# A change to a kernel

A Trainium2 kernel in raw Bass. Each change is traced through the code before it is run; then its result is given, and at the end why.

## The inputs

From the reference program:

~~~python
D_MODEL = 1024
BATCH = 1
SEQ = 1024
DEPTH = 1
DEC_BATCH = 1
DEC_SEQ = 32
PAST_LEN = 128
CHUNK = 64
Q_BLOCK = 128
RMS_EPS = 1e-6
NEG_INF = -1e30
MLA_HEADS = 8
QK_NOPE = 64
QK_ROPE = 32
QK_DIM = QK_NOPE + QK_ROPE
V_DIM = 64
Q_LORA = 256
KV_LORA = 128
ROPE_BASE = 10000.0
ATTN_SCALE = QK_DIM ** -0.5
RWKV_HEADS = 8
RWKV_HEAD = 64
RWKV_DIM = RWKV_HEADS * RWKV_HEAD
W_LORA = 64
A_LORA = 64
G_LORA = 128
LN_X_EPS = 64e-5
N_BRANCH = 2
BRANCH_DIM = 512
MLA_COLS = Q_LORA + KV_LORA + QK_ROPE
RWKV_COLS = 3 * RWKV_DIM + W_LORA + A_LORA + G_LORA
GATE_COLS = N_BRANCH * D_MODEL
IN_COLS = MLA_COLS + RWKV_COLS + GATE_COLS
N_GROUPS = 4
EXPERTS_PER_GROUP = 8
N_EXPERTS = N_GROUPS * EXPERTS_PER_GROUP
EXPERT_FF = 256
TOP_K = 2
MOE_BLOCK = 128
kernel_name = "hybrid_mla_rwkv7_hiermoe_stream_step"
~~~

The reference program's inputs, by name, type and shape:

~~~text
x_prompt: float32 [1, 1024, 1024]
x_sample: float32 [1, 32, 1024]
cache_kv_latent: float32 [1, 1, 128, 128]
cache_k_rope: float32 [1, 1, 128, 32]
state_wkv: float32 [1, 1, 8, 64, 64]
state_shift: float32 [1, 1, 1, 1792]
norm_mix_g: float32 [1, 1024]
w_in: float32 [1, 1024, 4256]
q_norm_g: float32 [1, 256]
w_uq: float32 [1, 256, 8, 96]
kv_norm_g: float32 [1, 128]
w_ukv: float32 [1, 128, 8, 128]
q_head_norm_g: float32 [1, 96]
k_head_norm_g: float32 [1, 96]
rwkv_mu: float32 [1, 1792]
rwkv_w0: float32 [1, 512]
rwkv_w2: float32 [1, 64, 512]
rwkv_a0: float32 [1, 512]
rwkv_a2: float32 [1, 64, 512]
rwkv_g2: float32 [1, 128, 512]
rwkv_k_k: float32 [1, 512]
rwkv_k_a: float32 [1, 512]
rwkv_r_k: float32 [1, 8, 64]
rwkv_lnx_g: float32 [1, 512]
rwkv_lnx_b: float32 [1, 512]
w_out: float32 [1, 2, 512, 1024]
norm_ffn_g: float32 [1, 1024]
w_router_group: float32 [1, 1024, 4]
b_router_group: float32 [1, 4]
w_router_expert: float32 [1, 1024, 4, 8]
b_router_expert: float32 [1, 4, 8]
w_expert_gate: float32 [1, 32, 1024, 256]
w_expert_up: float32 [1, 32, 1024, 256]
w_expert_down: float32 [1, 32, 256, 1024]
~~~

## The kernel

This version passes the check below. Parts that the changes do not touch are left out, as marked.

~~~python
import math
from contextlib import ExitStack
import concourse.bass as bass
from concourse import mybir
F32 = mybir.dt.float32
I32 = mybir.dt.int32
U32 = mybir.dt.uint32
ALU = mybir.AluOpType
ACT = mybir.ActivationFunctionType
AX = mybir.AxisListType.X
P = 128
D = 1024
DC = D // P
SEQ, DEC, PAST = 1024, 32, 128
NPT = SEQ // P
NT = NPT + 1
PAST_TILE = NT
# ... lines 18 to 79 left out
def inputs_stage(nc, io, early, held, block):
    HK = H * QK // 2
    with ExitStack() as c:
# ... lines 83 to 250 left out
        def _(dve):
# ... lines 252 to 270 left out
            def shifted(t):
# ... lines 272 to 278 left out
                elif t == NT - 2:
# ... lines 280 to 360 left out
        def _(act):
# ... lines 362 to 364 left out
            def root(t):
                act.wait_ge(r_ms, t + 1)
                act.activation(rs[:, t:t + 1], rs[:, t:t + 1], ACT.Sqrt).then_inc(r_root, 1)
# ... lines 368 to 415 left out
            root(0)
# ... lines 417 to 422 left out
            root(1)
            for t in range(NT):
# ... lines 425 to 428 left out
                if t + 2 < NT:
                    square(t + 2)
                    root(t + 2)
# ... lines 432 to 516 left out
def mixing(nc, io, early, held, inputs, hand_over, block):
    LEVELS = (2, 4, 8, 16, 32, 64)
    NL = len(LEVELS)
    TURNED = sum(2 * w <= 32 for w in LEVELS)
    UNITS, UW = 4, 512
    ITEMS = UNITS * NT
    LAST = NT - 1
    levels_of = lambda t: NL if t < LAST else sum(w < DEC for w in LEVELS)
    there = lambda t: 0 <= t < NT
    with ExitStack() as c:
# ... lines 527 to 543 left out
        BLOCKS_IN_TURN = [(h, g) for j in range(H // 2) for h in (j, j + H // 2) for g in range(2)]
        wa2, g2, ident, vecs, ln, same_head, causal, first, merge_mask, state_given = (early["consts"][n] for n in (
            "wa2 g2 ident vecs ln same_head causal first merge_mask state_given").split())
        w0, a0, k_k, k_a, r_k = (vecs[:, ZT + PAIRS * n:ZT + PAIRS * (n + 1)] for n in range(5))
        wg = [early["wg"][0], sb("wg1", [P, DC, UW])]
        hT = [early["hT"][0], sb("hT1", [P, DC, P])]
        hT_tail = sb("hT_tail", [P, DC, DEC])
        logits = [sb(f"logits{j}", [P, UW]) for j in range(2)]
        zms = early["zm"]
        la = sb("la", [P, P])
        sg = sb("sg", [P, P])
        kk = sb("kk", [P, PAIRS, P])
        kn = sb("kn", [P, PAIRS, P])
        sig = sb("sig", [P, PAIRS, P])
        av = sb("av", [P, PAIRS, P])
        cs = sb("cs", [P, PAIRS, P])
        csm = sig
        one = sb("one", [P, P])
        bias = sb("bias", [P, 2])
        eW = [sb(f"eW{m}", [P, PAIRS, P]) for m in range(3)]
        wc = [sb(f"wc{j}", [P, PAIRS]) for j in range(3)]
        k2 = sb("k2", [P, PAIRS, P])
        art = [sb(f"art{j}", [P, PAIRS, 2 * P]) for j in range(2)]
        bt = sb("bt", [P, PAIRS, P])
        kt = sb("kt", [P, PAIRS, P])
        rkk = kn
        tok = [sb(f"tok{j}", [P, 3, RD]) for j in range(2)]
        bon = [sb(f"bon{j}", [P, H]) for j in range(2)]
        gs = [sb(f"gs{j}", [P, RD]) for j in range(3)]
        M = [sb(f"M{j}", [P, H, 2, 2 * P]) for j in range(2)]
        T = sb("T", [P, H, HALF_T])
        U = [sb(f"U{j}", [P, H, HALF_T]) for j in range(2)]
        U_left = sb("U_left", [P, H, HALF_T])
        U_right = sb("U_right", [P, H, HALF_T])
        ident64 = sb("ident64", [P, HALF_T])
        L = [sb(f"L{i}", [P, H, Q if i < 2 else HALF_T]) for i in range(4)]
        low_of = lambda i: L[i % 2] if i < TURNED else L[i - 2]
        X = sb("X", [P, RD])
        W = sb("W", [P, RD])
        S = [sb(f"S{j}", [P, PAIRS, P]) for j in range(2)]
        grown = sb("grown", [P, PAIRS, P])
        y = sb("y", [P, H, RH])
        normed = sb("normed", [P, RD])
        bonus = sb("bonus", [P, RD])
        st = sb("st", [P, 2, H])
        (set_done, lora_in, kk_sq, lora_done, gate_done, gate_copied, kk_ready, w_sig, a_sig, nn_ready, nn_root,
         cs_ready, e_ready, inverse_ready, feats_ready, v_turned, v_copied, rows_done, rows_copied, bon_done, bon_copied, wc_ready,
         gram_done, gram_copied, T_ready, U_ready, low_done, low_copied, merge_done, merged, x_done, x_copied, w_done, w_copied,
         y_done, y_copied, d_done, s_ready, var_ready, var_root, out_ready, ob_stored, state_out, state_stored,
         logits_done, logits_copied, bonus_ready, lower_copied, U_begun, no_logits, tail_in, y_scaled, pool_step, dve_step) = (sem(n) for n in (
             "set_done lora_in kk_sq lora_done gate_done gate_copied kk_ready w_sig a_sig nn_ready nn_root "
             "cs_ready e_ready inverse_ready feats_ready v_turned v_copied rows_done rows_copied bon_done bon_copied wc_ready "
             "gram_done gram_copied T_ready U_ready low_done low_copied merge_done merged x_done x_copied w_done w_copied "
             "y_done y_copied d_done s_ready var_ready var_root out_ready ob_stored state_out state_stored "
             "logits_done logits_copied bonus_ready lower_copied U_begun no_logits tail_in y_scaled pool_step dve_step").split())
        logits_stored = [sem("logits_stored0"), sem("logits_stored1")]
        zm_in, hT_in, wg_in = ([early[f"{n}0"], sem(f"{n}1")] for n in ("zm_in", "hT_in", "wg_in"))
        consts_in = early["consts_in"]
        next_ones = hand_over()
        CONSTS = 11
        def after(eng, sem, n):
            if n > 0:
# ... lines 606 to 612 stand in the diff
        item_of = lambda f: f + f // LAST
        QUADS = [slice(DEC * n, DEC * n + DEC) for n in range(P // DEC)]
        FOLDED = UW // len(QUADS)
# ... lines 616 to 622 stand in the diff
        @block.sync
        def _(sp):
            def load_hT(f):
                if f >= UNITS * LAST:
                    return
                if f >= 2:
                    sp.wait_ge(logits_done, item_of(f - 2) + 1)
                sp.dma_start(hT[f % 2][:], io["hT_d"][f % LAST]).then_inc(hT_in[f % 2], 16)
            def load_wg(u):
                after(sp, logits_done, (u - 1) * NT)
                col = u % 2 * D + u // 2 * UW
                sp.dma_start(wg[u % 2][:], io["w_gates"][:, :, col:col + UW]).then_inc(wg_in[u % 2], 16)
            def load_zm(n):
                after(sp, bon_done, n - 1)
                after(sp, v_turned, n - 1)
                sp.dma_start(zms[n % 2][:], io["zm_d"][n]).then_inc(zm_in[n % 2], 16)
            def store_logits(q):
                sp.wait_ge(logits_copied, q + 1)
                if tile_of(q) < LAST:
                    sp.dma_start(io["gate_d"][tile_of(q), :, unit_of(q), :], logits[q % 2][:]).then_inc(logits_stored[q % 2], 16)
                    return
                for n, rows in enumerate(QUADS):
                    sp.dma_start(io["gate_d"][LAST, 0:DEC, unit_of(q), n * FOLDED:(n + 1) * FOLDED],
                                 logits[q % 2][rows, 0:FOLDED]).then_inc(logits_stored[q % 2], 16)
            sp.wait_ge(*inputs["z_done"])
            load_hT(1)
            sp.wait_ge(*inputs["zm_stored"])
            load_zm(1)
            inputs["store_z"](sp)
            inputs["store_heads"](sp)
            load_hT(2)
            store_logits(0)
            inputs["store_row"](sp)
            inputs["stored"](sp)
            load_hT(3)
            store_logits(1)
            load_wg(1)
# ... lines 660 to 674 stand in the diff
                            load_wg(unit_of(q) + 2)
                        store_logits(q)
                        q += 1
                if s + 3 < NT:
                    load_zm(s + 3)
                if s == 1:
                    for n in range(2):
                        sp.dma_start(io["gate_d"][LAST, DEC:, 2 * n:2 * n + 2, :], io["x"][LAST, DEC:, :].rearrange("p (a b) -> p a b", a=2)).then_inc(no_logits, 16)
                if s == LAST:
                    sp.wait_ge(state_out, 1)
                    sp.dma_start(io["wkv"][0], grown[:]).then_inc(state_stored, 16)
            sp.wait_ge(out_ready, NT)
            sp.dma_start(io["ob_d"][LAST], y[:]).then_inc(ob_stored, 16)
            sp.wait_ge(state_out, 2)
            sp.dma_start(io["wkv"][1], grown[:]).then_inc(state_stored, 16)
            sp.wait_ge(state_stored, 32)
            sp.wait_ge(ob_stored, 16 * NT)
            for j in range(2):
                sp.wait_ge(logits_stored[j], stores_upto(ITEMS + j))
            sp.wait_ge(no_logits, 32)
        @block.gpsimd
        def _(pool):
            pool.wait_ge(*inputs["z_done"])
            pool.memset(bias[:, 0:1], CENTRE)
            pool.memset(bias[:, 1:2], -CENTRE)
            pool.memset(one[:], 1.0).then_inc(set_done, 1)
            pool.wait_ge(inputs["over"], 1)
            pool.memset(L[2][:], 0.0)
            pool.memset(U_left[:], 0.0)
            pool.memset(S[0][:], 0.0).then_inc(set_done, 1)
            pool.wait_ge(lora_done, 1)
            pool.wait_ge(v_copied, 1)
            pool.wait_ge(gram_copied, PAIRS)
            give_back(pool, inputs["sems"])
            prime(pool, next_ones)
            step = InOrder(pool, pool_step)
            pool.wait_ge(consts_in, 16 * CONSTS)
            by_head = lambda a: a.rearrange("p (h d) -> p h d", h=H)
            yf = y[:].rearrange("p h d -> p (h d)")
            for t in range(NT):
                pool.wait_ge(v_copied, t + 1)
                pool.wait_ge(bon_copied, t + 1)
                step(pool.tensor_tensor(by_head(bonus[:]), by_head(tok[t % 2][:, 2, :]), spread(bon[t % 2][:].unsqueeze(2), [P, H, RH]), ALU.mult))
                pool.tensor_tensor(bonus[:], bonus[:], ln[:, 1, :], ALU.add).then_inc(bonus_ready, 1)
                pool.wait_ge(bonus_ready, t + 1)
                if t == LAST:
                    break
                pool.wait_ge(y_scaled, t + 1)
                step(pool.tensor_tensor(yf, yf, ln[:, 0, :], ALU.mult))
                step(pool.tensor_tensor(yf, yf, bonus[:], ALU.add))
                pool.wait_ge(gate_copied, t + 1)
                pool.tensor_tensor(yf, yf, gs[t % 3][:], ALU.mult).then_inc(out_ready, 1)
                pool.wait_ge(out_ready, t + 1)
        @block.vector
        def _(dve):
            step = InOrder(dve, dve_step)
            dve.wait_ge(consts_in, 16 * CONSTS)
            dve.wait_ge(*inputs["mixed"])
            step(dve.tensor_tensor(ident64[:], ident[:, 0:HALF_T], ident[:, HALF_T:], ALU.add))
            col = lambda a, n: spread(a.unsqueeze(2), [P, n, P])
            r_of, k_of = lambda n: zms[n % 2][:, 0:PAIRS], lambda n: zms[n % 2][:, PAIRS:2 * PAIRS]
            heads = lambda a: spread(a.unsqueeze(2), [P, H, RH])
# ... lines 737 to 753 left out
            def keys(n):
                dve.wait_ge(nn_root, n + 1)
                step(dve.reciprocal(kn[:], kn[:]))
                step(dve.tensor_tensor(kk[:], kk[:], kn[:], ALU.mult))
# ... lines 758 to 792 left out
            def start_T(n):
# ... lines 794 to 796 left out
                after(dve, low_done, NL * n)
# ... lines 798 to 800 left out
            def next_state(t):
                dve.wait_ge(d_done, t + 1)
                if t == LAST:
# ... lines 804 to 810 left out
                if t < LAST - 1:
                    ins.then_inc(s_ready, 1)
                    return
                step(ins)
                dve.tensor_scalar(grown[:], S_next[:], float(math.exp(CENTRE)), None, ALU.mult).then_inc(state_out, 1)
                if t == LAST - 1:
                    dve.wait_ge(state_out, 1)
                    dve.tensor_scalar(S_next[:], state_given[:], float(math.exp(-CENTRE)), None, ALU.mult).then_inc(s_ready, 1)
            def centred(t):
                dve.wait_ge(y_copied, t + 1)
                yt = y
                step(dve.tensor_reduce(st[:, 0], yt[:], AX, ALU.add))
                step(dve.tensor_scalar(st[:, 0], st[:, 0], 1.0 / RH, None, ALU.mult))
                step(dve.tensor_tensor(yt[:], yt[:], heads(st[:, 0]), ALU.subtract))
            def variance(t):
                yt, xh = y, normed[:].rearrange("p (h d) -> p h d", h=H)
                step(dve.tensor_tensor(xh, yt[:], yt[:], ALU.mult))
                step(dve.tensor_reduce(st[:, 1], xh, AX, ALU.add))
                dve.tensor_scalar(st[:, 1], st[:, 1], 1.0 / RH, GN_EPS, ALU.mult, ALU.add).then_inc(var_ready, 1)
            def finish(t):
                yt = y
                yf = yt[:].rearrange("p h d -> p (h d)")
                dve.wait_ge(var_root, t + 1)
                step(dve.reciprocal(st[:, 1], st[:, 1]))
                ins = dve.tensor_tensor(yt[:], yt[:], heads(st[:, 1]), ALU.mult)
                if t < LAST:
                    ins.then_inc(y_scaled, 1)
                    return
                step(ins)
                step(dve.tensor_tensor(yf, yf, ln[:, 0, :], ALU.mult))
                dve.wait_ge(bonus_ready, t + 1)
                step(dve.tensor_tensor(yf, yf, bonus[:], ALU.add))
                dve.wait_ge(gate_copied, t + 1)
                dve.tensor_tensor(yf, yf, gs[t % 3][:], ALU.mult).then_inc(out_ready, 1)
            def low(t, i):
                if i == NL - 1:
                    return
                dve.wait_ge(low_done, NL * t + i + 1)
                lo = low_of(i)
                mask = spread(merge_mask[:, i, :].unsqueeze(1).unsqueeze(1), [P, 2, H // 2, Q])
                dve.tensor_tensor(lo[:, :, 0:Q].rearrange("p (b h) i -> p b h i", b=2),
                                  solve[:, :, 0:P].rearrange("p b (h i) -> p b h i", i=Q), mask, ALU.mult).then_inc(low_copied, 1)
            def merge(t, i):
                w = LEVELS[i]
                u = U[t % 2]
                if i == NL - 1:
                    return
                dve.wait_ge(merge_done, NL * t + i + 1)
                halves = lambda a: a[:].rearrange("p (b h) (j e i) -> p b (h j) e i", b=2, e=2, i=w)
                flat = lambda n: solve[:, :, n * P:n * P + P].rearrange("p b (j i) -> p b j i", i=w)
                ins = dve.tensor_tensor(halves(T)[:, :, :, 0, :], halves(T)[:, :, :, 0, :], flat(1), ALU.add)
                if i >= TURNED:
                    for q, half in enumerate(HALVES):
                        right = u[half].rearrange("p h (j e i) -> p (h j) e i", e=2, i=w)[:, :, 1, :]
                        ins = dve.tensor_tensor(right, right, solve[half, q, 2 * P:].rearrange("p (j i) -> p j i", i=w), ALU.add)
                ins.then_inc(merged, 1)
                if i < TURNED:
                    dve.wait_ge(merged, NL * t + i + 1)
                    for of_T, of_U in blocks(t):
                        ins = dve.transpose(of_U, of_T)
                    ins.then_inc(U_ready, 1)
            for s in range(-1, NT + 1):
                step.lap()
                t, n = s - 1, s + 1
# ... lines 875 to 881 stand in the diff
                        if k == 0:
# ... lines 883 to 900 stand in the diff
                if there(n):
                    start_T(n)
            finish(LAST)
        @block.scalar
        def _(act):
            def lora(n):
                act.wait_ge(zm_in[n % 2], 16 * (n // 2 + 1))
                after(act, lora_done, n)
                after(act, gate_done, n)
                act.activation(la[0:W_LORA, :], zms[n % 2][0:W_LORA, 12, :], ACT.Tanh)
                act.activation(sg[:], zms[n % 2][:, 13, :], ACT.Sigmoid).then_inc(lora_in, 1)
            def squares(n):
                act.wait_ge(kk_ready, n + 1)
                after(act, feats_ready, n)
                act.activation(kn[:], kk[:], ACT.Square).then_inc(kk_sq, 1)
            def sigmoids(n):
                act.wait_ge(lora_done, n + 1)
                after(act, cs_ready, n)
                after(act, e_ready, 3 * n)
                after(act, inverse_ready, n)
                for to, bank, off, done in ((sig, C0, w0, w_sig), (av, C1, a0, a_sig)):
                    for p in range(PAIRS):
                        ins = act.activation(to[:, p, :], banks[bank][:, p * P:(p + 1) * P], ACT.Sigmoid, bias=off[:, p:p + 1])
                    ins.then_inc(done, 1)
            def key_root(n):
                act.wait_ge(nn_ready, n + 1)
                act.activation(kn[:], kn[:], ACT.Sqrt).then_inc(nn_root, 1)
            def decay(n):
                act.wait_ge(cs_ready, n + 1)
                if n == 0:
                    act.wait_ge(set_done, 1)
                after(act, feats_ready, n)
                after(act, s_ready, n - 2)
                for m, (src, b, sign) in enumerate(((cs, 1, 1.0), (csm, 0, -1.0), (cs, 0, -1.0))):
                    act.activation(eW[m][:], src[:], ACT.Exp, bias=bias[:, b:b + 1], scale=sign * KAPPA).then_inc(e_ready, 1)
                rows = P if n < LAST else DEC
                act.activation(wc[n % 3][:], cs[:, :, rows - 1], ACT.Exp, scale=-KAPPA).then_inc(wc_ready, 1)
            def gate(n):
                act.wait_ge(gate_done, n + 1)
                after(act, out_ready, n - 2)
                act.activation(gs[n % 3][:], banks[C0][:], ACT.Copy).then_inc(gate_copied, 1)
            def values(n):
                act.wait_ge(v_turned, n + 1)
                after(act, y_done, n - 1)
                after(act, bonus_ready, n - 1)
                act.activation(tok[n % 2][:, 2, :], banks[XD][:], ACT.Copy).then_inc(v_copied, 1)
            def rows(n):
                act.wait_ge(rows_done, n + 1)
                after(act, d_done, n - 1)
                act.activation(tok[n % 2][:, 0, :], banks[C0][:], ACT.Copy)
                act.activation(tok[n % 2][:, 1, :], banks[C1][:], ACT.Copy).then_inc(rows_copied, 1)
            def bonus_factors(n):
                act.wait_ge(bon_done, n + 1)
                after(act, bonus_ready, n - 1)
                act.activation(bon[n % 2][:], banks[XD][:, 0:H], ACT.Copy).then_inc(bon_copied, 1)
            def copy_x(t):
                act.wait_ge(x_done, t + 1)
                act.activation(X[:], banks[XD][:], ACT.Copy).then_inc(x_copied, 1)
            def copy_w(t):
                act.wait_ge(w_done, t + 1)
                act.activation(W[:], banks[WY][:], ACT.Copy).then_inc(w_copied, 1)
            def copy_lower(t):
                if t < LAST:
                    act.wait_ge(merged, NL * t + NL - 1)
# ... lines 965 to 967 left out
                for h in (0, H // 2):
                    for g, to in ((0, U_left), (1, U_right))[0:2 if t < LAST else 1]:
                        a, b = column_of(h), place_of(h, g)
                        ins = act.activation(to[HALVES[g], a:a + H // 2, :], U[t % 2][HALVES[side_of(h, g)], b:b + H // 2, :], ACT.Copy)
                ins.then_inc(lower_copied, 1)
            def last_low(t):
                act.wait_ge(low_done, NL * t + NL)
                act.activation(low_of(NL - 1)[:, 0:H // 2, :], solve[:, 0, 0:2 * P].rearrange("p (h i) -> p h i", h=H // 2), ACT.Copy).then_inc(low_copied, 1)
            def last_merge(t):
                act.wait_ge(merge_done, NL * t + NL)
                after(act, w_done, t)
                act.activation(U_right[0:HALF_T, :, :].rearrange("p (b h) i -> p b h i", b=2),
                               solve[0:HALF_T, :, 2 * P:].rearrange("p b (h i) -> p b h i", h=H // 2), ACT.Copy).then_inc(merged, 1)
            def copy_y(t):
                act.wait_ge(y_done, t + 1)
                after(act, ob_stored, 16 * t)
                act.activation(y[:], banks[WY][:].rearrange("p (h d) -> p h d", h=H), ACT.Copy).then_inc(y_copied, 1)
            def root(t):
                act.wait_ge(var_ready, t + 1)
                act.activation(st[:, 1], st[:, 1], ACT.Sqrt).then_inc(var_root, 1)
            done = [0]
            def copy_logits():
                q = done[0]
                act.wait_ge(logits_done, q + 1)
                after(act, logits_stored[q % 2], stores_upto(q))
                n = UW if tile_of(q) < LAST else FOLDED
                act.activation(logits[q % 2][:, 0:n], banks[FILLS[q % 2]][:, 0:n], ACT.Copy).then_inc(logits_copied, 1)
                done[0] += 1
            def copy_logits_upto(matmuls):
                while done[0] < ITEMS and parts_upto(done[0] + 1) <= matmuls:
                    copy_logits()
            issued = BEGUN
            for s in range(-1, NT + 1):
                t, n = s - 1, s + 1
                for k in range(2 * NL):
                    issued = min(parts_upto(ITEMS), issued + fill_of(s, k))
                    if k == 0:
                        if there(n):
                            lora(n)
                        if there(t):
                            copy_x(t)
                        if there(n):
                            squares(n)
                    copy_logits_upto(issued)
                    if there(n):
                        if k == 2:
                            sigmoids(n)
                            key_root(n)
                        if k == 3:
                            decay(n)
                            gate(n)
                        if k == 6:
                            values(n)
                        if k == 7:
                            rows(n)
                        if k == 8:
                            bonus_factors(n)
                    if there(t):
                        if k == 2:
                            copy_w(t)
                        if k == 5:
                            copy_y(t)
                    if there(s) and k == 10:
                        copy_lower(s)
                    if there(s) and levels_of(s) == NL:
                        if k == 10:
# ... lines 1034 to 1040 stand in the diff
            filled = [0, 0]
            def fill(count):
                for _ in range(count):
                    q, part = filled
                    if q == ITEMS:
                        return
                    u = unit_of(q)
                    if part == 0:
                        if tile_of(q) < LAST:
                            pe.wait_ge(hT_in[full_of(q) % 2], 16 * (full_of(q) // 2 + 1))
                        else:
                            pe.wait_ge(tail_in, 16)
                        if tile_of(q) == 0:
                            pe.wait_ge(wg_in[u % 2], 16 * (u // 2 + 1))
                        after(pe, logits_copied, q - 1)
                    for k in range(DC * part // parts_of(q), DC * (part + 1) // parts_of(q)):
                        if tile_of(q) < LAST:
                            mm = pe.matmul(banks[FILLS[q % 2]][:], hT[full_of(q) % 2][:, k, :], wg[u % 2][:, k, :], start=(k == 0), stop=(k == DC - 1))
                            continue
                        for n, rows in enumerate(QUADS):
                            mm = pe.matmul(banks[FILLS[q % 2]][rows, 0:FOLDED], hT_tail[:, k, :], wg[u % 2][:, k, n * FOLDED:(n + 1) * FOLDED],
                                           start=(k == 0), stop=(k == DC - 1), tile_position=(0, DEC * n))
                    filled[:] = (q, part + 1) if part + 1 < parts_of(q) else (q + 1, 0)
                    if filled[1] == 0:
                        mm.then_inc(logits_done, 1)
            def lora(n):
                if n == 0:
                    pe.wait_ge(*inputs["turned_copied"])
                pe.wait_ge(lora_in, n + 1)
                after(pe, gram_copied, PAIRS * n)
                for p in range(PAIRS):
                    cols = slice(p * P, (p + 1) * P)
                    pe.matmul(banks[C0][:, cols], wa2[0:W_LORA, cols], la[0:W_LORA, :], start=True, stop=True)
                    pe.matmul(banks[C1][:, cols], wa2[W_LORA:, cols], zms[n % 2][W_LORA:, 12, :], start=True, stop=True)
                pe.wait_ge(kk_sq, n + 1)
                after(pe, bon_copied, n)
                after(pe, x_copied, n - 1)
                for p in range(PAIRS):
                    mm = pe.matmul(banks[XD][:, p * P:(p + 1) * P], same_head[:], kn[:, p, :], start=True, stop=True)
                mm.then_inc(lora_done, 1)
            def gate(n):
                pe.wait_ge(w_sig, n + 1)
                pe.matmul(banks[C0][:], sg[:], g2[:], start=True, stop=True).then_inc(gate_done, 1)
            def values(n):
                after(pe, s_ready, n - 1)
                pe.wait_ge(nn_ready, n + 1)
                for p in range(PAIRS):
                    mm = pe.transpose(banks[XD][:, p * P:(p + 1) * P], zms[n % 2][:, 2 * PAIRS + p, :], ident[:])
                mm.then_inc(v_turned, 1)
            def rows(n):
                pe.wait_ge(inverse_ready, n + 1)
                pe.wait_ge(gate_copied, n + 1)
                pe.wait_ge(a_sig, n + 1)
                for p in range(PAIRS):
                    cols = slice(p * P, (p + 1) * P)
                    pe.transpose(banks[C0][:, cols], kt[:, p, :], ident[:])
                    mm = pe.transpose(banks[C1][:, cols], bt[:, p, :], ident[:])
                mm.then_inc(rows_done, 1)
            def bonus_factors(n):
                pe.wait_ge(feats_ready, n + 1)
                pe.wait_ge(v_copied, n + 1)
                for p in range(PAIRS):
# ... lines 1103 to 1129 left out
            def solved(t):
                pe.wait_ge(x_copied, t + 1)
                pe.wait_ge(merged, NL * t + levels_of(t))
# ... lines 1133 to 1135 left out
                for h in range(H):
                    cols = slice(h * RH, (h + 1) * RH)
                    if t == LAST:
# ... lines 1139 to 1143 left out
            def state(t):
                real = P if t < LAST else DEC
# ... lines 1146 to 1155 left out
                mm.then_inc(d_done, 1)
            def outputs(t):
                for p in range(PAIRS):
                    for q in HALVES:
                        pe.matmul(banks[WY][q, p * P:(p + 1) * P], art[t % 2][:, p, P:][:, q], S[t % 2][:, p, :], start=True, stop=False)
                    for h in (2 * p, 2 * p + 1):
                        cols = slice(h * RH, (h + 1) * RH)
                        for q in HALVES:
                            pe.matmul(banks[WY][q, cols], M[t % 2][:, h, 0, P:][:, q], W[:, cols], start=False, stop=False)
                        for q in HALVES:
                            mm = pe.matmul(banks[WY][q, cols], M[t % 2][:, h, 1, P:][:, q], tok[t % 2][:, 2, cols],
                                           start=False, stop=(h % 2 == 1))
                mm.then_inc(y_done, 1)
            def low(t, i):
                if i == 0:
                    pe.wait_ge(T_ready, t + 1)
                    after(pe, merged, NL * t)
                else:
                    pe.wait_ge(merged, NL * t + i)
                m = M[t % 2]
                if i == NL - 1:
                    for h in IN_TURN:
                        out = solve[HALVES[side_of(h, 1)], 0, h % (H // 2) * RH:(h % (H // 2) + 1) * RH]
                        mm = pe.matmul(out, m[0:HALF_T, h, 0, HALF_T:P], T[0:HALF_T, slot_of(h, 0), :], start=True, stop=True)
                else:
                    for h, g in BLOCKS_IN_TURN:
                        left = T[HALVES[g], slot_of(h, g), :].rearrange("p (j e i) -> p j e i", e=2, i=LEVELS[i])[:, :, 0, :]
                        out = solve[HALVES[side_of(h, g)], g, h % (H // 2) * Q:(h % (H // 2) + 1) * Q]
                        mm = pe.matmul(out, m[HALVES[g], h, 0, HALVES[g]], left, start=True, stop=True)
                mm.then_inc(low_done, 1)
            def merge(t, i):
                u, lo = U[t % 2], low_of(i)
                pe.wait_ge(low_copied, NL * t + i + 1)
                if 1 <= i <= TURNED:
                    pe.wait_ge(U_ready, TURNED * t + i)
                if i == NL - 1:
                    for h in IN_TURN:
                        row, col = side_of(h, 1), 2 * P + h % (H // 2) * RH
                        mm = pe.matmul(solve[0:HALF_T, row, col:col + RH], lo[HALVES[row], h % (H // 2), :],
                                       u[HALVES[row], place_of(h, 1), :], start=True, stop=True)
                else:
                    for h, g in BLOCKS_IN_TURN:
                        row, at = side_of(h, g), place_of(h, g)
                        col = P + h % (H // 2) * Q
                        mm = pe.matmul(solve[HALVES[g], row, col:col + Q], u[HALVES[row], at, :], lo[HALVES[row], at, 0:Q], start=True, stop=True)
                    if i >= TURNED:
                        for h, g in BLOCKS_IN_TURN:
                            row, at = side_of(h, g), place_of(h, g)
                            col = 2 * P + at * Q
                            mm = pe.matmul(solve[HALVES[row], row, col:col + Q], lo[HALVES[row], at, :], u[HALVES[row], at, Q:], start=True, stop=True)
                mm.then_inc(merge_done, 1)
            pe.wait_ge(*inputs["kv_copied"])
            fill(BEGUN)
            inputs["turn_heads"](pe)
            pe.wait_ge(consts_in, 16 * CONSTS)
            for s in range(-1, NT + 1):
                t, n = s - 1, s + 1
                if s == 0:
                    pe.wait_ge(set_done, 2)
                for k in range(2 * NL):
                    solving = there(s) and k // 2 < levels_of(s)
# ... lines 1217 to 1227 stand in the diff
                        if k == 4:
                            state(t)
                        if k == 5:
                            outputs(t)
                    if there(n):
                        if k == 1:
                            lora(n)
                        if k == 3:
                            gate(n)
                        if k == 6:
                            values(n)
                        if k == 7:
                            rows(n)
                        if k == 8:
                            bonus_factors(n)
                        if k >= 8:
                            products(n, k - 8)
    return sems
def load_head(sp, io, early, h, j, sem):
    head = lambda x: x[:, :, bass.ds(h, 1), :]
    sp.dma_start(early["qT"][j], head(io["qT_d"][0:NT]).rearrange("t d o n -> d t (o n)")).then_inc(sem, 16)
    sp.dma_start(early["kT"][j], head(io["kT_d"]).rearrange("t d o n -> d t (o n)")).then_inc(sem, 16)
    sp.dma_start(early["v"][j], head(io["v_d"]).rearrange("t p o n -> p t (o n)")).then_inc(sem, 16)
def attention(nc, io, keep, early, signals, used):
    STEPS = NT
    with ExitStack() as c:
        sb = lambda n, s: c.enter_context(nc.sbuf_tensor("c_" + n, s, F32))
        sem = lambda n: signals[n]
        ps = lambda n, s: c.enter_context(nc.psum_tensor("c_" + n, s, F32))
        score = [ps(f"score{i}", [P, 2, 512]) for i in range(2)]
        turned = [ps(f"turned{i}", [P, 512]) for i in range(3)]
        acc = ps("acc", [P, 512])
        ident = sb("ident", [P, P])
        qT, kT, v = early["qT"], early["kT"], early["v"]
        qT[1], kT[1], v[1] = sb("qT1", [QK, NT, P])[:], sb("kT1", [QK, NT + 1, P])[:], sb("v1", [P, NT + 1, VD])[:]
        probs = [keep["gate"][1].rearrange("p a b -> p (a b)")[:, i * NPT * P:(i + 1) * NPT * P] for i in range(2)]
        probsT = [keep["o"][1].rearrange("p a (b c) -> p (a b) c", c=P), sb("probsT1", [P, NPT, P])]
        top = sb("top", [P, 2])
        total = sb("total", [P, 3])
        inv = sb("inv", [P, 1])
        out = [sb(f"out{j}", [P, NT, VD]) for j in range(2)]
        (const_in, score_done, score_free, top_ready, exp_done, turn_done, turn_dve, turn_act, pv_done, acc_copied,
         total_free, dve_step) = (sem(n) for n in (
             "const_in score_done score_free top_ready exp_done turn_done turn_dve turn_act pv_done acc_copied "
             "total_free dve_step").split())
        head_in = [early["head_in0"], sem("head_in1")]
        HEAD_START = (0, START)
        out_stored = [sem("out_stored0"), sem("out_stored1")]
        begun = keep["begun"]
        block = c.enter_context(nc.Block())
        keys = [[(k, P) for k in range(i + 1)] for i in range(NPT)] + [[(PAST_TILE, P), (NPT, DEC)]]
        width = [sum(n for _, n in ks) for ks in keys]
        ROUND = 2 * STEPS
        ROUNDS = H // 2
        head_of = lambda p: p // STEPS % 2
        TILE_ORDER = (NPT - 1, 0, NPT - 2, 1, NPT - 3, 2, NPT - 4, NPT, 3)
        tile_of = lambda p: TILE_ORDER[p % STEPS]
        WIDE = sum(len(ks) > 4 for ks in keys)
        wide_before = lambda u, p: 2 * WIDE * u + WIDE * (p // STEPS) + sum(len(keys[TILE_ORDER[n]]) > 4 for n in range(p % STEPS))
        def banks_of(p):
            lone, pair = ((1, (0, 2)), (2, (0, 1)))[head_of(p)]
            if len(keys[tile_of(p)]) > 4:
# ... lines 1290 to 1296 left out
        def _(sp):
# ... lines 1298 to 1318 left out
            sp.dma_start(begun["o0"][:, 1, :], io["ob_d"][NPT].rearrange("p h d -> p (h d)")).then_inc(keep["begun_in"]["o"], 16)
# ... lines 1320 to 1326 left out
        def _(dve):
# ... lines 1328 to 1335 left out
            def copy_turned(u, p):
                s, bank, to = tile_of(p), turned[banks_of(p)[0]], probsT[p % 2]
                n = min(4, len(keys[s]))
# ... lines 1339 to 1370 left out
        def _(act):
# ... lines 1372 to 1384 left out
            def copy_turned(u, p):
                n = len(keys[tile_of(p)])
# ... lines 1387 to 1402 left out
        def _(pe):
# ... lines 1404 to 1417 left out
            def turn(u, p):
                b, s = p % 2, tile_of(p)
                wide = len(keys[s]) > 4
                pe.wait_ge(exp_done, ROUND * u + p + 1 + START)
                for n, (_, m) in enumerate(keys[s]):
# ... lines 1423 to 1426 left out
            def values(u, p):
# ... lines 1428 to 1430 left out
                if len(keys[s]) > 4:
                    pe.wait_ge(turn_act, wide_before(u, p) + 1 + START)
                pe.wait_ge(acc_copied, G + START)
                for n, (k, m) in enumerate(keys[s]):
                    for q in (slice(0, P // 2), slice(P // 2, P)):
                        mm = pe.matmul(acc[q, 0:VD], probsT[p % 2][0:m, n, q], v[j][0:m, k, :], start=(n == 0), stop=(n == len(keys[s]) - 1))
# ... lines 1437 to 1451 left out
def merge(nc, io, keep, next_ones, block):
    UNITS = 4
    with ExitStack() as c:
# ... lines 1455 to 1458 left out
        wr, br, ident, before, g_ffn, count_up, real, token, places, nobody, fold, g_cols = (begun[n] for n in "wr br ident before g_ffn count_up real token places nobody fold g_cols".split())
# ... lines 1460 to 1486 left out
        run, route, table, row_of = keep["run"], keep["route"], keep["table"], keep["row_of"]
# ... lines 1488 to 1512 left out
        def _(sp):
            def load_o(t):
# ... lines 1515 to 1518 left out
                sp.dma_start(o[t % 2][:, 1, :], io["ob_d"][TILES[t]].rearrange("p h d -> p (h d)")).then_inc(o_in[t % 2], 16)
# ... lines 1520 to 1781 left out
        def _(pe):
# ... lines 1783 to 1808 left out
            def project(t, u, between=None):
# ... lines 1810 to 1812 left out
                elif u == 0:
                    pe.wait_ge(mixed_done, 1)
                elif u <= 2:
# ... lines 1816 to 1910 left out
        run, route = keep["run"], keep["route"]
# ... lines 1912 to 1928 left out
        over = sb("over", [P, NT, 2])
# ... lines 1930 to 2242 left out
            run=sb("run", [P, NE]),
# ... lines 2244 to 2284 left out
def lay_out(inputs):
    import numpy as np
    i = {k: np.ascontiguousarray(v) for k, v in inputs.items()}
# ... lines 2288 to 2302 left out
        of = 2 * b * (np.arange(P // 4) // b)
# ... lines 2304 to 2346 left out
SCRATCH = dict(h2_d=(NT, P, D), oa_d=(NT, P, H, VD), ob_d=(NT, P, H, RH), hT_d=(NT, P, DC, P), gate_d=(NT, P, 4, 512), zm_d=(NT, P, ZT, P), v_d=(NT + 1, P, H, VD), qT_d=(NT + 1, QK, H, P), kT_d=(NT + 1, QK, H, P))
def kernel(**inputs):
# ... lines 2349 to 2353 left out
    io = {n: nc.dram_tensor(n, a.shape, mybir.dt.from_np(a.dtype), kind="ExternalInput").ap() for n, a in arrays.items()}
    for n, s in OUTPUTS.items():
        io[n] = nc.dram_tensor(n, s, F32, kind="ExternalOutput").ap()
    for n, s in SCRATCH.items():
        io[n] = nc.dram_tensor(n, s, F32, kind="Internal").ap()
# ... lines 2359 to 2372 left out
~~~

## The check

Each version is built for the chip and then run in the instruction-level simulator with its race detector on. The run must end, and the outputs must be finite and agree with the reference within bounds. A version can fail by a data race, a semaphore race, a deadlock, NaN or inf, wrong values, a read of memory that it has not written, or a refusal by the build. The simulator fills memory that was never written with NaN and refuses most reads of bytes that still belong to an earlier tile.

## Change 1, to the kernel above

~~~diff
--- before.py
+++ after.py
@@ -606,7 +606,7 @@
                 eng.wait_ge(sem, n)
         unit_of, tile_of = lambda q: q // NT, lambda q: q % NT
         FILL_FIRST = (3,) * NL + (2,) * NL
-        FILL_STEADY = (2, 2, 2, 2, 3, 2, 2, 4, 2, 1, 1, 2)
+        FILL_STEADY = (3, 2, 0, 3, 0, 6, 2, 4, 1, 1, 1, 2)
         FILL_TAIL = (2, 2, 2, 2, 2, 2, 2, 2, 1, 1, 1, 1)
         FILL_END = (1, 0, 0, 2, 0, 1, 4, 0, 0, 0, 0, 0)
         full_of = lambda q: q - unit_of(q)
@@ -616,7 +616,7 @@
         parts_of = lambda q: DC if tile_of(q) < LAST else 2
         parts_upto = lambda q: (q // NT * NT - q // NT + q % NT) * DC + q // NT * 2
         BEGUN = 6
-        fill_upto = lambda s: BEGUN + sum(fill_of(i, k) for i in range(-1, s + 1) for k in range(2 * NL))
+        fill_upto = lambda s, k: BEGUN + sum(fill_of(i, j) for i in range(-1, s + 1) for j in range(2 * NL if i < s else k + 1))
         stores_upto = lambda q: 16 * sum(1 if tile_of(i) < LAST else len(QUADS) for i in range(q % 2, q, 2))
         def fill_of(s, k):
             return (FILL_FIRST if s < 0 else FILL_STEADY if s < LAST else FILL_TAIL if s == LAST else FILL_END)[k]
@@ -660,15 +660,15 @@
             sp.dma_start(hT_tail[:], io["hT_d"][LAST][:, :, 0:DEC]).then_inc(tail_in, 16)
             q = 2
             for s in range(-1, NT + 1):
-                if s >= 2:
-                    sp.wait_ge(out_ready, s - 1)
-                    sp.dma_start(io["ob_d"][s - 2], y[:]).then_inc(ob_stored, 16)
-                for item in range(6):
-                    if s == LAST and item == 2:
+                for k in range(2 * NL):
+                    if s >= 2 and k == 5:
+                        sp.wait_ge(out_ready, s - 1)
+                        sp.dma_start(io["ob_d"][s - 2], y[:]).then_inc(ob_stored, 16)
+                    if s == LAST and k == 7:
                         sp.wait_ge(bon_done, NT)
                         sp.wait_ge(v_turned, NT)
                         load_head(sp, io, early, 0, 0, early["head_in0"])
-                    if q < ITEMS and parts_upto(q + 1) <= fill_upto(s):
+                    while q < ITEMS and parts_upto(q + 1) <= fill_upto(s, k):
                         if tile_of(q) < LAST:
                             load_hT(full_of(q) + 2)
                         elif unit_of(q) + 2 < UNITS:
@@ -875,7 +875,7 @@
                 for k in range(2 * NL):
                     if there(s) and k // 2 < levels_of(s):
                         (low, merge)[k % 2](s, k // 2)
-                    if there(t) and k == 8:
+                    if t == LAST and k == 8:
                         centred(t)
                         variance(t)
                     if there(n):
@@ -883,18 +883,23 @@
                             keys_squared(n)
                         if k == 2:
                             sums(n)
-                        if k == 3:
+                        if k == 4:
                             decays(n)
-                        if k == 4:
-                            keys(n)
                         if k == 6:
                             scaled_inverse(n)
                         if k == 7:
                             scaled_ar(n)
                         if k >= 8:
                             products(n, k - 8)
-                    if k == 1 and there(t - 1):
-                        finish(t - 1)
+                    if there(t - 1):
+                        if k == 0:
+                            centred(t - 1)
+                        if k == 1:
+                            variance(t - 1)
+                        if k == 4:
+                            finish(t - 1)
+                    if there(n) and k == 4:
+                        keys(n)
                     if there(t):
                         if k == 5:
                             next_state(t)
@@ -1034,7 +1039,9 @@
                             last_low(s)
                         if k == 11:
                             last_merge(s)
-                    if there(t) and k == 11:
+                    if there(t - 1) and k == 2:
+                        root(t - 1)
+                    if t == LAST and k == 11:
                         root(t)
         @block.tensor
         def _(pe):
@@ -1217,11 +1224,13 @@
                     if k == 0:
                         if there(t):
                             right_side(t)
-                        fill(fill_of(s, k))
+                        fill(fill_of(s, k) - 1 if solving else fill_of(s, k))
                     if solving:
                         (low, merge)[k % 2](s, k // 2)
                     if k > 0:
                         fill(fill_of(s, k))
+                    elif solving:
+                        fill(1)
                     if there(t):
                         if k == 2:
                             solved(t)
~~~

### Trace

1. The hunks in order.
 - `FILL_STEADY` gets new counts; it sets how the PE gate matmuls into `banks[FILLS[..]]` are spread over the slots k.
 - `fill_upto` takes `(s, k)`; only the sync queue uses it in the printed lines.
 - The sync loop walks k = 0..11. The `ob_d` store moves to k == 5, the head load to k == 7, and `if` becomes `while`. Touched: `ob_stored`, `out_ready`, `logits_copied`, `hT_in`, `wg_in`.
 - Vector: `centred`/`variance` at k == 8 remain only for t == LAST. Other tiles run them at k = 0 and 1 of the next s, with `finish` at k == 4. `decays` moves from k 3 to k 4, and `keys` goes after `finish`. Touched: `y`, `st`, `normed`, `var_ready`, `y_scaled`.
 - Scalar: `root(t - 1)` at k == 2, and `root(LAST)` at k == 11.
 - Tensor: at k == 0 of a solving step, one fill part goes after `low(s, 0)`.

2. Do the fill counts still total the work? Old steady: 2+2+2+2+3+2+2+4+2+1+1+2 = 25. New: 3+2+0+3+0+6+2+4+1+1+1+2 = 25. The total is `BEGUN` 6 + 30 (s = -1) + 8·25 + 20 (s = 8) + 8 (s = 9) = 264, and `parts_upto(36)` = (36 − 4)·8 + 4·2 = 264. The k == 0 split issues 3 − 1 and then 1 for s = 0..7, and 2 − 1 and then 1 for s = 8, where `levels_of(8)` is 4, so `solving` holds. At s = 9 and s = -1 nothing is solving and the whole count is issued. No part is lost.

3. Does sync handle every item? `q` starts at 2 after `store_logits(0)` and `store_logits(1)`. The `while` handles each item whose last part falls at or before (s, k). At (9, 6) `fill_upto` is 264, so q reaches 36. Each item still gets one store, and either `load_hT(full_of(q) + 2)` or, for the tail tile in units 0 and 1, `load_wg`. The load waits `logits_done` for the very item just finished, so an `hT` slot is not overwritten while read. The number and order of increments on `hT_in`, `wg_in` and `logits_stored` do not change.

4. Is the tile order of `y` kept? Trip s = 2: t = 1, t − 1 = 0. Tile 0 was copied by `copy_y(0)` at s = 1, k = 5. At s = 2 Vector runs `centred(0)` (waits `y_copied` 1), then `variance(0)` giving `var_ready` 1; Scalar runs `root(0)` at k = 2; `finish(0)` at k = 4 waits `var_root` 1 and increments `y_scaled` to 1; the Pool gates it and `out_ready` becomes 1. Sync at k = 5 waits `out_ready, 1` and stores `ob_d[0]`. `copy_y(1)` at k = 5 waits `ob_stored` 16. So the single `y` is overwritten only after its store has landed.
 Trip s = 5: `finish(3)`, `out_ready` 4, store `ob_d[3]`, `copy_y(4)` waits `ob_stored` 64 = four stores. It agrees.
 Trip s = 9: tile 7 goes through k = 0, 1, 4; sync waits `out_ready` 8 and stores `ob_d[7]`; `copy_y(8)` waits 128; then `centred(8)`, `variance(8)` at k = 8, `root(8)` at k = 11, and `finish(LAST)` after the loop. `there(t - 1)` at s = 9 means tile 7 only, so tile 8 runs once. The last sync wait on `out_ready` is for `NT`.

5. Can `st` be overwritten early? For t < LAST, `finish` ends with an unstepped multiply reading `st[:, 1]`, which increments `y_scaled`. The next write to `st` lies behind `y_copied` of the following tile, hence behind `ob_stored`, `out_ready` and `y_scaled`. `root` on Scalar is bracketed by `var_ready` and `var_root`. The Trainium skill warns that the Vector pipeline drain does not make a same-engine read-after-write safe; inside `centred` and `variance` each producer goes through `step`, and the last goes through a semaphore round trip.

6. Does Scalar wait for itself through `gate(n)`? At s, k = 3, n = s + 1, `after(act, out_ready, n - 2)` asks for s − 1, which is tile s − 2. That tile's `finish` is now at Vector k = 4, later than Scalar's own slot. At s = 4: Scalar is held at k = 3 until `out_ready` 3, so Vector must reach `finish(2)` without any Scalar work after `gate(5)`.
 - `var_root` 3 comes from `root(2)` at Scalar k = 2, issued earlier.
 - Vector's `low(4, 2)` at k = 4 needs `low_done` 27, from PE `low` at k = 4, which needs `merged` 26 from Vector k = 3.
 - PE before that point has `gate(5)`, which waits `w_sig` 6 from Scalar k = 2, and `solved(3)`, whose printed waits are `x_copied` and `merged`.
 - PE's fills up to k = 3 need `logits_copied` only for items two behind; Scalar runs `copy_logits_upto(issued)` at k = 3 before `gate`. The fill at k = 4 is 0, and in any case stands after `low`.
 - `keys(n)`, which waits `nn_root`, comes after `finish` and is supplied by `key_root` at Scalar k = 2.
 No cycle among the printed lines.

7. Might `decays(n)` close that cycle? Its body is left out. It runs before `finish` in k = 4. If it waits for `e_ready` or `wc_ready`, Scalar's `decay(n)` precedes `gate(n)` in k = 3. If it is what supplies `cs_ready`, Scalar's `decay` waits at k = 3 and Vector still reaches `decays` by the route of step 6. Both readings proceed. The order `decays`, then `keys`, is as before, so the shared `kn`/`rkk` and `sig`/`csm` keep their sequence.

8. Can the sync queue, parked at k = 5 on `out_ready`, starve an earlier link? Everything finished through k = 4 has been stored and its successor loads issued. Scalar's `copy_logits` in k ≤ 4 needs the store of item q − 2, which sync issues in k ≤ 4. The new six-part burst at k = 5 may finish an item whose copy needs such a store; sync is waiting only on `finish(s - 2)`, already issued at k = 4, and on the Pool, whose `gate_copied` for tile s − 2 was met at s − 3. A burst crossing the two-part tail item needs copies that Scalar does at k = 5 before `copy_y`, so neither blocks.

9. What of the Pool's later work? `bonus` for tile s − 1 follows `out_ready` for tile s − 2. Scalar's `values(n)` at k = 6 waits `bonus_ready` n − 1 = s, that same tile s − 1. The Pool reaches it after `finish(s - 2)` at k = 4. At s = 8 and 9, n is out of range and these waits vanish. At t == LAST the Pool breaks after `bonus_ready`, and `finish(LAST)` consumes it.

10. Head load at s = 8, k = 7: it still waits `bon_done` 9 and `v_turned` 9, both met by PE at s = 7, and it still follows the `out_ready` 7 wait. The state store at the end of s = 8 precedes sync's k = 5 wait at s = 9, so `state_out` 1 is taken in turn.

11. PSUM: the moved fill part writes the same FILLS bank under the same `logits_copied` guard, and PE order between `low` and the fill carries no shared output in the printed lines. No buffer is added and no operand is new. How `step.lap()` counts is left out; per lap only a handful of `step` calls move.

12. Forecast: a pass. The riskiest access is Scalar's overwrite of `y` in `copy_y`, closed by `after(act, ob_stored, 16 * t)`. The riskiest wait is `gate(n)` on a `finish` that now sits later; it is closed because `root(t - 1)` at k = 2 precedes it. What remains is risk in the omitted bodies of `decays`, `sums` and `InOrder`.

Verdict before the run: it passes the check (chance of passing: 87 in 100).

### Result

The version passed the check. It also gave the right result on a Trainium2 chip.

## Why change 1 passed

A near version failed with a data race:

~~~text
RaceCondition: Single-core race (core 0)
WRITE(r_zm) without proper synchronization with prior op WRITE(r_zm) that updates r_head_in0 to 16, but this WRITE only waited on r_head_in0 >= 0. Both are SDMA packets (numbered per (queue, engine) ring, over the whole run, in the order their producers registered them): prior is packets on HWDGE queue of SP (qSPDynamicHW) engines 0,1,2,3,4,5,6,7,8,9,10,11,12,13,14,15 (#211 on engine 0); current is packets on HWDGE queue of SP (qSPDynamicHW) engines 0,1,2,3,4,5,6,7,8,9,10,11,12,13,14,15 (#214 on engine 0): same ring (engine 0), but no packet from #211 up to (not including) #214 carries DMB or  [cut]
[cut]
~~~

From that version to this one:

~~~diff
--- before.py
+++ after.py
@@ -661,15 +661,13 @@
             q = 2
             for s in range(-1, NT + 1):
-                items = 0
                 for k in range(2 * NL):
                     if s >= 2 and k == 5:
                         sp.wait_ge(out_ready, s - 1)
                         sp.dma_start(io["ob_d"][s - 2], y[:]).then_inc(ob_stored, 16)
-                    if s == LAST and items == 2:
+                    if s == LAST and k == 7:
                         sp.wait_ge(bon_done, NT)
                         sp.wait_ge(v_turned, NT)
                         load_head(sp, io, early, 0, 0, early["head_in0"])
                     while q < ITEMS and parts_upto(q + 1) <= fill_upto(s, k):
-                        items += 1
                         if tile_of(q) < LAST:
                             load_hT(full_of(q) + 2)
~~~

The place that could most easily break is the sync queue's head load. `load_head` issues three DMAs, for `qT`, `kT` and `v`, and waits on nothing itself. It must therefore run exactly once at s == LAST, after `bon_done` and `v_turned` reach `NT`. `if s == LAST and k == 7:` fires in one trip.

The near version tested `items == 2` inside the k loop, while `items` changes only when an item completes. At s = 8 the fill count starts at 236 and reaches 238 at k = 0, 246 at k = 4 and 254 at k = 9. Items end at 238, 246 and 254, so `items` is 2 at the test in k = 5, 6, 7, 8 and 9, and the load would be issued five times.

The message fits: the prior packets are #211 and the current ones #214. A gap of three equals one `load_head`, so the pair is likely the first `qT` load and its repeat. That `early["qT"]` lies in `zm` is taken from the name `r_zm`; the allocation is left out. The deciding rule comes from the message, and the Trainium skill agrees: two DMAs on one queue are not ordered in their writes. The near version on a chip: not run.

The trace in hindsight. The trace reached the pass mainly through steps 4 and 6: the single `y` is guarded by `ob_stored`, and `gate(n)` waits on a `finish` whose `root(t - 1)` precedes it at k = 2. Recounted, 264 parts, `low_done` 27, `merged` 26 and `ob_stored` 64 and 128 hold.

Step 10 gave the head load's waits but did not test how often it is issued, which is the risk the near version exposed; `k == 7` makes it once. Step 7 rested on guesses about the omitted `decays`, and step 11 left the count in `step.lap()` open. For this version the run settles that these bodies cause no deadlock or race that the checker sees; the chip run gave the right result.

To carry over. When a once-per-iteration DMA is moved into a finer loop, count the trips in which its condition holds: a test on a counter that stays unchanged across trips repeats the load, and repeats on one queue are not ordered in their writes.
